# A change to a kernel

A Trainium2 kernel in Tile. Each change is traced through the code before it is run; then its result is given, and at the end why.

## The inputs

From the reference program:

~~~python
D_MODEL = 1024
BATCH = 1
SEQ = 512
DEPTH = 2
DEC_BATCH = 1
DEC_SEQ = 32
PAST_LEN = 128
CHUNK = 64
N_MEM = 256
BRANCH = 2 * D_MODEL
MIX_W = 3 * D_MODEL // 2
MEM_W = D_MODEL // 2
MEM_HEADS = 4
MEM_HD = MEM_W // MEM_HEADS
RW_HD = 64
RW_HEADS = MIX_W // RW_HD
LORA = 64
RW_PROJ = 3 * MIX_W + 2 * LORA
RW_IN = RW_PROJ + MEM_W + BRANCH
DF_HD = 64
DF_HEADS = MIX_W // (2 * DF_HD)
DF_VD = 2 * DF_HD
DF_IN = 3 * MIX_W + MEM_W + BRANCH
Q_BLOCK = 128
N_RWKV = (DEPTH + 1) // 2
N_DIFF = DEPTH // 2
EPS = 1e-6
GN_EPS = 64e-5
NEG_INF = -1e30
kernel_name = 'hybrid_rwkv7_diffattn_stream_step'
~~~

The reference program's inputs, by name, type and shape:

~~~text
x_prompt: float32 [1, 512, 1024]
mem_prompt: float32 [1, 256, 1024]
x_sample: float32 [1, 32, 1024]
state_rwkv: float32 [1, 1, 24, 64, 64]
state_shift: float32 [1, 1, 4736]
cache_k: float32 [1, 1, 128, 12, 128]
cache_v: float32 [1, 1, 128, 12, 128]
cache_mem_k: float32 [2, 1, 256, 4, 128]
cache_mem_v: float32 [2, 1, 256, 4, 128]
norm_w: float32 [2, 1024]
mem_norm_w: float32 [2, 1024]
w_mem_k: float32 [2, 1024, 512]
w_mem_v: float32 [2, 1024, 512]
w_out: float32 [2, 2048, 1024]
final_norm_w: float32 [1024]
rw_in: float32 [1, 1024, 7296]
rw_mu: float32 [1, 4736]
rw_w0: float32 [1, 1536]
rw_w_up: float32 [1, 64, 1536]
rw_a0: float32 [1, 1536]
rw_a_up: float32 [1, 64, 1536]
rw_k_k: float32 [1, 1536]
rw_k_a: float32 [1, 1536]
rw_r_k: float32 [1, 24, 64]
rw_ln_w: float32 [1, 1536]
rw_ln_b: float32 [1, 1536]
df_in: float32 [1, 1024, 7168]
df_lq1: float32 [1, 64]
df_lk1: float32 [1, 64]
df_lq2: float32 [1, 64]
df_lk2: float32 [1, 64]
df_subln: float32 [1, 128]
~~~

## The kernel

This version passes the check below. Parts that the changes do not touch are left out, as marked.

~~~python
import math
from contextlib import ExitStack
import concourse.bass as bass
import concourse.tile as tile
from concourse import mybir
from concourse.masks import make_identity
F32 = mybir.dt.float32
F32R = mybir.dt.float32r
BF16 = mybir.dt.bfloat16
I32 = mybir.dt.int32
AF = mybir.ActivationFunctionType
ALU = mybir.AluOpType
AX = mybir.AxisListType
P = 128
D = 1024
KT = D // P
TP = 512
TS = 32
T = TP + TS
TH = T // 2
MIXW = 1536
NPAIR = MIXW // P
NMEM = 256
MH = 4
RW_PROJ = 3 * MIXW + 128
NPROJ = RW_PROJ // P
EPS = 1e-6
GN_EPS = 64e-5
KAPPA = 0.5 * math.exp(-0.5)
LAM_INIT = 0.8 - 0.6 * math.exp(-0.3)
NCL = 3
NBLK = 34
CW = 9 * 65
CU = 8 * 65 + 33
class Trunk:
    def __init__(self, ctx, tc, a, outs):
        self.ctx, self.tc, self.nc, self.a, self.o = ctx, tc, tc.nc, a, outs
    def pool(self, name, bufs, space=None, ctx=None):
        kw = {} if space is None else {"space": space}
        return (ctx or self.ctx).enter_context(self.tc.tile_pool(name=name, bufs=bufs, **kw))
    def rsqrt(self, y, x, pool, tag):
        nc = self.nc
        t = pool.tile(list(y.shape), F32, tag=tag, name=tag)
        nc.vector.tensor_scalar(y.bitcast(I32), x.bitcast(I32), -0.5, float(0x5F3759DF), ALU.mult, ALU.add)
        for _ in range(3):
            nc.vector.scalar_tensor_tensor(t[:], y, -0.5, y, ALU.mult, ALU.mult)
            nc.vector.tensor_tensor(t[:], t[:], x, ALU.mult)
            nc.vector.scalar_tensor_tensor(y, t[:], 1.5, y, ALU.add, ALU.mult)
    def consts(self):
        nc, a = self.nc, self.a
        c = self.pool("const", 1)
        self.c = c
        self.ident = c.tile([P, P], F32, name="ident")
        make_identity(nc, self.ident[:])
        pA = c.tile([P, P], F32, name="pA")
        pB = c.tile([P, P], F32, name="pB")
        self.PA = c.tile([P, P], F32, name="PA")
        self.PB = c.tile([P, P], F32, name="PB")
        rows = [("rw_mu", NPROJ), ("rw_w0", 12), ("rw_a0", 12), ("rw_k_k", 12), ("rw_k_a", 12)]
        r0 = 0
        for name, n in rows:
            nc.sync.dma_start(pA[r0 : r0 + n, :], a[name][0].rearrange("(j p) -> j p", p=P))
            r0 += n
        nc.sync.dma_start(pA[r0 : r0 + 12, :], a["rw_r_k"][0].rearrange("(j u) d -> j (u d)", u=2))
        r0 += 12
        for name in ("rw_ln_w", "rw_ln_b"):
            nc.sync.dma_start(pA[r0 : r0 + 12, :], a[name][0].rearrange("(j p) -> j p", p=P))
            r0 += 12
        nA = r0
        r0 = 0
        for src, n in (
            (a["norm_w"].rearrange("l (j p) -> (l j) p", p=P), 16),
            (a["mem_norm_w"].rearrange("l (j p) -> (l j) p", p=P), 16),
            (a["state_shift"][0, 0].rearrange("(j p) -> j p", p=P), NPROJ),
            (a["df_subln"], 1),
        ):
            nc.sync.dma_start(pB[r0 : r0 + n, :], src)
            r0 += n
        nB = r0
        for src, dst, n in ((pA, self.PA, nA), (pB, self.PB, nB)):
            ps = self.psm.tile([P, 512], F32, tag="m", name="ps_par")
            nc.tensor.transpose(ps[:, :n], src[:n, :], self.ident[:n, :n])
            nc.vector.tensor_copy(dst[:, :n], ps[:, :n])
        PA, PB = self.PA, self.PB
        self.mu = PA[:, 0:37]
        self.kk = PA[:, 61:73]
        self.rk = PA[:, 85:97]
        self.lnw = PA[:, 97:109]
        self.lnb = PA[:, 109:121]
        self.nw = [PB[:, 0:8], PB[:, 8:16]]
        self.mnw = [PB[:, 16:24], PB[:, 24:32]]
        self.subln = PB[:, 69:70]
        dv = c.tile([P, 160], F32, name="dv")
        self.omm = dv[:, 0:37]
        nc.vector.tensor_scalar(self.omm, self.mu, -1.0, 1.0, ALU.mult, ALU.add)
        self.mus = dv[:, 37:74]
        nc.vector.tensor_tensor(self.mus, self.mu, PB[:, 32:69], ALU.mult)
        self.hw0 = dv[:, 74:86]
        self.ha0 = dv[:, 86:98]
        nc.vector.tensor_scalar(dv[:, 74:98], PA[:, 37:61], 0.5, None, ALU.mult)
        self.nkk = dv[:, 98:110]
        nc.vector.tensor_scalar(self.nkk, self.kk, -1.0, None, ALU.mult)
        self.ka2 = dv[:, 110:122]
        nc.vector.tensor_scalar(self.ka2, PA[:, 73:85], 0.5, None, ALU.mult)
        self.omka = dv[:, 122:134]
        nc.vector.tensor_scalar(self.omka, PA[:, 73:85], -0.5, 1.0, ALU.mult, ALU.add)
        self.subs = dv[:, 134:135]
        nc.vector.tensor_scalar(self.subs, self.subln, 0.5 * (1.0 - LAM_INIT), None, ALU.mult)
    def consts_rwkv(self, c):
        nc, a = self.nc, self.a
        mk = c.tile([P, 4, P], F32, name="mk")
# ... lines 112 to 121 left out
        mks = c.tile([64, 2, 64], F32, name="mks")
# ... lines 123 to 130 left out
        self.hsel = c.tile([P, 2], F32, name="hsel")
# ... lines 132 to 134 left out
        self.hblk = c.tile([P, P], F32, name="hblk")
# ... lines 136 to 138 left out
        self.hs4 = c.tile([20, 5, P], F32R, name="hs4")
        t4 = self.rp.tile([20, 5, P], F32, tag="zr", name="t4", bufs=2)
        u4 = self.rp.tile([20, 5, P], F32, tag="zr", name="u4", bufs=2)
        v4 = self.rp.tile([20, 5, P], F32, tag="bk", name="v4", bufs=1)
# ... lines 143 to 147 left out
        self.smask = c.tile([P, CW], BF16, name="smask")
        nc.gpsimd.memset(self.smask[:], 1.0)
        nc.gpsimd.memset(self.smask[:].rearrange("p (c w) -> p c w", w=65)[:, :, 0:1], 0.0)
        self.cumin = c.tile([P, CW], F32, name="cumin")
# ... lines 152 to 154 left out
        self.ui = c.tile([NCL * NBLK, nr, 32], F32, name="ui")
        ii = self.rp.tile([NCL * NBLK, nr, 32], F32, tag="rkv", name="ii", bufs=6)
        cl = c.tile([NCL * NBLK, 1], F32, name="cl")
        nc.gpsimd.iota(cl[:], pattern=[[0, 1]], base=0, channel_multiplier=1, allow_small_or_imprecise_dtypes=True)
        cls = c.tile([NCL * NBLK, 1], F32, name="cls")
        nc.vector.tensor_scalar(cls[:], cl[:], float(NBLK), None, ALU.is_ge)
        for k in range(2, NCL):
            cl2 = c.tile([NCL * NBLK, 1], F32, name=f"cl2{k}")
# ... lines 163 to 167 left out
        self.TT = [c.tile([P, 8, 64], F32, name=f"TT{i}") for i in range(2)]
        for t in self.TT:
            nc.gpsimd.memset(t[:], 0.0)
        self.SB = [[c.tile([P, P], F32, name=f"SB{i}{j}") for j in range(2)] for i in range(2)]
        self.SS = [c.tile([P, P], F32, name=f"SS{i}") for i in range(2)]
# ... lines 173 to 175 left out
        self.shc = c.tile([P, 2, NPROJ], F32, name="shc")
    def weights(self, src, c0, n=P):
        nc = self.nc
        raw = self.wp.tile([P, KT, n], F32, tag="raw", name="raw", bufs=3)
        nc.sync.dma_start(raw[:], src[:, c0 : c0 + n].rearrange("(k p) c -> p k c", p=P))
        hi = self.wp.tile([P, KT, n], F32R, tag="whi", name="whi", bufs=2)
        lo = self.wp.tile([P, KT, n], F32R, tag="wlo", name="wlo", bufs=2)
        nc.scalar.copy(hi[:], raw[:])
        nc.vector.tensor_tensor(lo[:], raw[:], hi[:].bitcast(F32), ALU.subtract)
        return hi, lo
    def gemm(self, blocks, xs, cols=T):
        nc = self.nc
        ps = self.psg.tile([P, 2, 512], F32, tag="g", name="ps_g")
# ... lines 189 to 199 left out
    def proj(self, src, c0):
        ps = self.gemm([self.weights(src, c0)], [(self.hh, self.hl)])
        return ps[:, :, :TH]
    @staticmethod
    def two(ap):
        return ap.rearrange("p (s c) -> p s c", s=2)
    def load_tokens(self, src, n, pool, ss, col):
        nc = self.nc
        xt = pool.tile([P, D], F32, tag="xt", name="xt", bufs=5)
        nc.sync.dma_start(xt[:n, :], src)
        junk = pool.tile([P, D], F32, tag="junk", name="junk", bufs=2)
        nc.scalar.activation(junk[:n, :], xt[:n, :], AF.Square, accum_out=ss[:n, col : col + 1])
        return xt
    def inputs(self):
        nc, a = self.nc, self.a
        self.xscr = self.dp.tile([KT, P, T], F32, name="xscr")
        with ExitStack() as ctx:
            p = self.pool("inp", 1, ctx=ctx)
            ss = p.tile([P, 7], F32, name="ss")
# ... lines 219 to 222 left out
            rs = p.tile([P, 7], F32, name="rs")
            se = p.tile([P, 7], F32, name="se")
# ... lines 225 to 227 left out
            for i in range(5):
                n = P if i < 4 else TS
                t = p.tile([P, D], F32, tag="xs", name="xs", bufs=5)
                nc.vector.tensor_scalar(t[:n, :], xt[i][:n, :], rs[:n, i : i + 1], None, ALU.mult)
                xs.append(t)
            for k in range(KT):
                ps = self.psg.tile([P, 2, 512], F32, tag="g", name="ps_t")
                px = self.psg.tile([P, 2, 512], F32, tag="g", name="ps_x")
                f = slice(k * P, k * P + P)
                for i in range(5):
# ... lines 238 to 241 left out
                    nc.tensor.transpose(o, xt[i][:n, f], self.ident[:n, :n])
                for s, c0, n in ((0, 0, TP), (1, TP, TS)):
                    hv = self.hh[:, k, c0 : c0 + n]
                    nc.scalar.activation(hv, ps[:, s, :n], AF.Copy, scale=self.nw[0][:, k : k + 1])
                    nc.vector.scalar_tensor_tensor(self.hl[:, k, c0 : c0 + n], ps[:, s, :n], self.nw[0][:, k : k + 1],
                                                   hv.bitcast(F32), ALU.mult, ALU.subtract)
                xo = p.tile([P, T], F32, tag="xo", name="xo", bufs=2)
                nc.scalar.copy(xo[:, :TP], px[:, 0, :])
                nc.scalar.copy(xo[:, TP:], px[:, 1, :TS])
                nc.sync.dma_start(self.xscr[k], xo[:])
            mt = [self.load_tokens(a["mem_prompt"][0, i * P : i * P + P, :], P, p, ss, 5 + i) for i in range(2)]
# ... lines 253 to 255 left out
            for i in range(2):
                t = p.tile([P, D], F32, tag="xs", name="xs", bufs=5)
                nc.vector.tensor_scalar(t[:], mt[i][:], rs[:, 5 + i : 6 + i], None, ALU.mult)
                ms.append(t)
            self.mscr = self.dp.tile([P, KT, NMEM], F32, name="mscr")
            for k in range(0, KT, 2):
                ps = self.psm.tile([P, 512], F32, tag="m", name="ps_mt")
# ... lines 263 to 266 left out
                mo = p.tile([P, 2, NMEM], F32, tag="mo", name="mo", bufs=2)
                nc.scalar.copy(mo[:], ps[:].rearrange("p (j m) -> p j m", j=2))
                nc.sync.dma_start(self.mscr[:, k : k + 2, :], mo[:])
    def shifted(self, j, ps, tag, bufs):
        nc, p = self.nc, self.rp
        raw = p.tile([P, T + 1], F32, tag="raw0", name="raw0", bufs=2)
        nc.gpsimd.memset(raw[:, 0:1], 0.0)
        nc.scalar.copy(self.two(raw[:, 1:]), ps)
        nc.gpsimd.tensor_copy(self.shc[:, :, j : j + 1], raw[:, TP : T + 1 : TS].unsqueeze(2))
        out = p.tile([P, T], F32, tag=tag, name=tag, bufs=bufs)
        nc.gpsimd.tensor_scalar(out[:], raw[:, 1:], self.omm[:, j : j + 1], None, ALU.mult)
        for c0, n in ((0, TP), (TP + 1, TS - 1)):
            nc.vector.scalar_tensor_tensor(out[:, c0 : c0 + n], raw[:, c0 : c0 + n], self.mu[:, j : j + 1],
                                           out[:, c0 : c0 + n], ALU.mult, ALU.add)
        nc.vector.tensor_tensor(out[:, TP : TP + 1], out[:, TP : TP + 1], self.mus[:, j : j + 1], ALU.add)
        return out
    def lora_in(self):
        nc = self.nc
        s = self.shifted(36, self.proj(self.a["rw_in"][0], 36 * P), "psl", 1)
        nc.scalar.activation(s[:64, :], s[:64, :], AF.Tanh)
        self.lora = s
    def rw_proj(self, pr):
        w = self.a["rw_in"][0]
        return [self.shifted(12 * q + pr, self.proj(w, q * MIXW + pr * P), "rkv", 6) for q in range(3)]
    def rw_prep(self, pr, rkv):
        nc, p = self.nc, self.rp
        st = {"pr": pr}
        r, k, v = rkv
        f = slice(pr * P, pr * P + P)
        up = p.tile([P, P], F32, tag="up", name="up", bufs=1)
        nc.sync.dma_start(up[:64, :], self.a["rw_w_up"][0, :, f])
        nc.sync.dma_start(up[64:, :], self.a["rw_a_up"][0, :, f])
        col = lambda t: t[:, pr : pr + 1]
        th = p.tile([P, T], F32, tag="tmp", name="th", bufs=2)
        ta = p.tile([P, T], F32, tag="ta", name="ta", bufs=1)
        for rows, dst, bias in ((slice(0, 64), th, self.hw0), (slice(64, P), ta, self.ha0)):
            for s in range(2):
                h = slice(s * TH, s * TH + TH)
                ps = self.psm.tile([P, 512], F32, tag="m", name="ps_wa")
                nc.tensor.matmul(ps[:, :TH], up[rows, :], self.lora[rows, h], start=True, stop=True)
                nc.scalar.activation(dst[:, h], ps[:, :TH], AF.Tanh, bias=col(bias), scale=0.5)
        ci = self.cumin
        ch = lambda t: t[:, : 8 * 65].rearrange("p (c w) -> p c w", w=65)
        nc.gpsimd.tensor_scalar(ch(ci[:])[:, :, 1:], th[:, :TP].rearrange("p (c w) -> p c w", w=64), 1.0, None, ALU.add)
        nc.gpsimd.tensor_scalar(ci[:, 521:CU], th[:, TP:], 1.0, None, ALU.add)
        cum = p.tile([P, CW], F32, tag="cum", name="cum", bufs=1)
        nc.vector.tensor_tensor_scan(cum[:, :CU], self.smask[:, :CU], ci[:, :CU], 0.0, ALU.mult, ALU.add)
        de = p.tile([P, CW], F32, tag="de", name="de", bufs=1)
        di = cum
        nc.scalar.activation(de[:, :CU], cum[:, :CU], AF.Exp, scale=-KAPPA)
        nc.scalar.activation(di[:, :CU], cum[:, :CU], AF.Exp, scale=KAPPA)
        dl = p.tile([P, 9], F32, tag="dl", name="dl", bufs=2)
        nc.vector.tensor_copy(dl[:, :8], ch(de[:])[:, :, 64])
        nc.vector.tensor_copy(dl[:, 8:9], de[:, CU - 1 : CU])
        st["dl"] = dl
        sq = p.tile([P, T], F32, tag="tmp", name="sq", bufs=2)
        nc.scalar.activation(sq[:], k[:], AF.Square, scale=col(self.kk))
        pss = self.psm.tile([P, 512], F32, tag="m", name="ps_ss")
        for i in range(5):
            n = P if i < 4 else TS
            nc.tensor.matmul(pss[:n, 2 * i : 2 * i + 2], sq[:, i * P : i * P + n], self.hsel[:], start=True, stop=True)
        ks = p.tile([P, 10], F32, tag="ks", name="ks", bufs=2)
# ... lines 329 to 331 left out
        rs = p.tile([P, 20], F32, tag="rs", name="rs", bufs=2)
        self.rsqrt(rs[:, :10], ks[:], p, "nt10")
        rh = p.tile([P, 10], F32R, tag="rh", name="rh", bufs=2)
        nc.vector.tensor_copy(rh[:], rs[:, :10])
        nc.vector.tensor_tensor(rs[:, 10:], rs[:, :10], rh[:].bitcast(F32), ALU.subtract)
        nc.vector.tensor_copy(rs[:, :10], rh[:].bitcast(F32))
        pst = self.psm.tile([P, 512], F32, tag="m", name="ps_rt")
        nc.tensor.transpose(pst[:20, :P], rs[:], self.ident[:])
        r4 = p.tile([20, P], F32R, tag="r4", name="r4", bufs=1)
        nc.scalar.copy(r4[:], pst[:20, :P])
        nk = p.tile([P, T], F32, tag="nk", name="nk", bufs=1)
        for q, c0, n in ((0, 0, TP), (1, TP, TS)):
            psb = self.psm.tile([P, 512], F32, tag="m", name="ps_b")
            for i in range(4) if q == 0 else (4,):
                m = P if i < 4 else TS
                nc.tensor.matmul(psb[:, i % 4 * P : i % 4 * P + m], self.hs4[:, i, :], r4[:, :m], start=True, stop=True)
            nc.vector.scalar_tensor_tensor(nk[:, c0 : c0 + n], k[:, c0 : c0 + n], col(self.nkk), psb[:, :n],
                                           ALU.mult, ALU.mult)
        kf = p.tile([P, T], F32, tag="tmp", name="kf", bufs=2)
        nc.gpsimd.tensor_scalar(kf[:], ta[:], col(self.ka2), col(self.omka), ALU.mult, ALU.add)
        k2 = k
        nc.vector.tensor_tensor(k2[:], k[:], kf[:], ALU.mult)
        na = p.tile([P, T], F32, tag="tmp", name="na", bufs=2)
        nc.gpsimd.tensor_scalar(na[:], ta[:], -0.5, -0.5, ALU.mult, ALU.add)
        ba = p.tile([P, T], F32, tag="ta", name="ba", bufs=1)
        nc.gpsimd.tensor_tensor(ba[:], nk[:], na[:], ALU.mult)
        zr = p.tile([P, 1088], F32, tag="zr", name="zr", bufs=2)
        bk = p.tile([P, 1088], F32, tag="bk", name="bk", bufs=1)
        st["zr"] = zr
        ch4 = lambda t: t[:, : 8 * 65].rearrange("p (i a w) -> p i a w", a=2, w=65)
        tok = lambda t: t[:, :TP].rearrange("p (i a w) -> p i a w", a=2, w=64)
        quad = lambda t: t[:, :1024].rearrange("p (i q w) -> p i q w", q=4, w=64)
        for dst, z, x, d, o in ((zr, 1, nk, de, 0), (zr, 0, r, de, 1), (bk, 1, ba, di, 1), (bk, 0, k2, di, 1)):
            q = quad(dst[:])
            ov = q[:, :, 1:3, :] if z else q[:, :, 0:4:3, :]
            nc.vector.tensor_tensor(ov, tok(x[:]), ch4(d[:])[:, :, :, o : o + 64], ALU.mult)
            so = 1024 if z else 1056
            nc.vector.tensor_tensor(dst[:, so : so + 32], x[:, TP:], d[:, 520 + o : 552 + o], ALU.mult)
        rkk = p.tile([P, T], F32, tag="tmp", name="rkk", bufs=2)
        nc.vector.scalar_tensor_tensor(rkk[:], r[:], col(self.rk), k2[:], ALU.mult, ALU.mult)
        bv = p.tile([P, T], F32, tag="bv", name="bv", bufs=2)
        for s in range(2):
            h = slice(s * TH, s * TH + TH)
            psq = self.psm.tile([P, 512], F32, tag="m", name="ps_q")
            nc.tensor.matmul(psq[:, :TH], self.hblk[:], rkk[:, h], start=True, stop=True)
            nc.vector.tensor_tensor(bv[:, h], psq[:, :TH], v[:, h], ALU.mult)
        nc.gpsimd.tensor_scalar(bv[:], bv[:], col(self.lnb), None, ALU.add)
        st["bv"] = bv
        at = p.tile([P, 2, 2, 4, P], F32, tag="at", name="at", bufs=2)
        ats = p.tile([64, 2, 64], F32, tag="ats", name="ats", bufs=2)
        st["at"], st["ats"] = at, ats
        for q in range(2):
            ps = [self.psm.tile([P, 4, P], F32, tag="m", name="ps_at") for _ in range(2)]
# ... lines 385 to 390 left out
            for h in range(2):
                nc.vector.tensor_tensor(at[:, q, h], ps[h][:], self.mk[:], ALU.mult)
        ps = [self.psm.tile([P, 512], F32, tag="m", name="ps_ats") for _ in range(2)]
        for h in range(2):
# ... lines 395 to 397 left out
        bt = [p.tile([P, 4, P], F32, tag="bt", name="bt", bufs=3) for _ in range(2)]
        sv = [p.tile([P, 4, P], F32, tag="sv", name="sv", bufs=3) for _ in range(2)]
        bt.append(p.tile([P, 1, P], F32, tag="bts", name="bts", bufs=2))
        sv.append(p.tile([P, 1, P], F32, tag="svs", name="svs", bufs=2))
        st["bt"], st["sv"] = bt, sv
        for q in range(2):
            ps = self.psm.tile([P, 512], F32, tag="m", name="ps_bt")
# ... lines 405 to 408 left out
        ps = self.psm.tile([P, 512], F32, tag="m", name="ps_bts")
        nc.tensor.transpose(ps[:64, :P], bk[:, 1024:1088], self.ident[:])
        nc.tensor.transpose(ps[:64, P : 2 * P], v[:, TP - 32 :], self.ident[:])
        nc.scalar.copy(bt[2][:64, 0, :], ps[:64, :P])
        nc.scalar.copy(sv[2][32:64, 0, :], ps[32:64, P : 2 * P])
        ps = self.psm.tile([P, 512], F32, tag="m", name="ps_v")
# ... lines 415 to 420 left out
        m3 = p.tile([NCL * NBLK, 32, 32], F32, tag="bk", name="m3", bufs=1)
        u3 = p.tile([NCL * NBLK, self.nr, 32], F32, tag="u3", name="u3", bufs=1)
        sc1 = self.dp.tile([NBLK, 32, 32], F32, tag="sc1", name="sc1", bufs=2)
        sc2 = self.dp.tile([NBLK, 32, 32], F32, tag="sc2", name="sc2", bufs=2)
        for e in range(2):
            for b in range(2):
                o = (64 if e == 0 else 0) + 32 * b
                n = (e * 2 + b) * 8
                nc.sync.dma_start(sc1[n : n + 8].rearrange("b s t -> s b t"),
                                  at[o : o + 32].rearrange("p q h c t -> p (q h c) t")[:, e:16:2, o : o + 32])
        nc.sync.dma_start(sc1[32:34].rearrange("h s t -> s h t"), ats[:32, :, :32])
        for q in range(NCL):
            nc.sync.dma_start(m3[q * NBLK : (q + 1) * NBLK], sc1[:])
        nc.gpsimd.tensor_copy(u3[:], self.ui[:])
        tm = p.tile([NCL * NBLK, self.nr, 32], F32, tag="tm", name="tm", bufs=1)
        for kx in range(31):
            n = kx // NCL + 1
            wd = 31 - kx
            sh = [NCL * NBLK, n, wd]
            nc.vector.tensor_tensor(tm[:, :n, :wd], u3[:, :n, kx : kx + 1].to_broadcast(sh),
                                    m3[:, kx : kx + 1, kx + 1 :].to_broadcast(sh), ALU.mult)
            nc.vector.tensor_tensor(u3[:, :n, kx + 1 :], u3[:, :n, kx + 1 :], tm[:, :n, :wd], ALU.add)
        for q in range(NCL):
            n = len(range(q, 32, NCL))
            nc.sync.dma_start(sc2[:, q : 32 : NCL, :], u3[q * NBLK : (q + 1) * NBLK, :n, :])
        tt = self.TT[pr % 2]
        tts = p.tile([32, 2, 32], F32, tag="tts", name="tts", bufs=2)
        st["tt"], st["tts"] = tt, tts
        t1 = p.tile([P, 8, 32], F32, tag="t1", name="t1b", bufs=1)
        wm = p.tile([P, 8, 32], F32, tag="wm", name="wm", bufs=1)
        for e in range(2):
            o = 64 if e == 0 else 0
            for b in range(2):
                n = (e * 2 + b) * 8
                nc.sync.dma_start(tt[o + 32 * b : o + 32 * b + 32, :, 32 * b : 32 * b + 32],
                                  sc2[n : n + 8].rearrange("b s t -> s b t"))
        nc.sync.dma_start(tts[:], sc2[32:34].rearrange("h s t -> s h t"))
        ps = self.psm.tile([P, 512], F32, tag="m", name="ps_w1")
        for e in range(2):
            o = 64 if e == 0 else 0
            nc.vector.transpose(t1[o : o + 32], tt[o : o + 32, :, :32])
            for b in range(8):
                nc.tensor.matmul(ps[o + 32 : o + 64, b * 32 : b * 32 + 32],
                                 at[o : o + 32, b // 4, b // 2 % 2, b % 2 * 2 + e, o + 32 : o + 64], t1[o : o + 32, b, :],
                                 start=True, stop=True)
            nc.scalar.copy(wm[o + 32 : o + 64], ps[o + 32 : o + 64, :256].rearrange("p (b c) -> p b c", b=8))
        ps = self.psm.tile([P, 512], F32, tag="m", name="ps_w2")
        for e in range(2):
            o = 64 if e == 0 else 0
            for b in range(8):
                nc.tensor.matmul(ps[o : o + 32, b * 32 : b * 32 + 32], wm[o + 32 : o + 64, b, :],
                                 tt[o + 32 : o + 64, b, 32:64], start=True, stop=True)
            nc.scalar.copy(tt[o : o + 32, :, 32:64], ps[o : o + 32, :256].rearrange("p (b c) -> p b c", b=8))
        return st
    def rw_chain(self, st):
        nc, p, pr = self.nc, self.rp, st["pr"]
        zr, bt, sv, at, tt, dl = (st[n] for n in ("zr", "bt", "sv", "at", "tt", "dl"))
        yt = p.tile([P, 5, P], F32, tag="yt", name="yt", bufs=2)
        st["yt"] = yt
        nc.gpsimd.memset(yt[:, 4, :], 0.0)
        def chunk(c, zo, ro, vo, L, zcol, rcol, S, Snew, A, Ti, Tz, first, yout):
            n = 2 * L
            cv, cb = sv[c // 4][:, c % 4, :], bt[c // 4][:, c % 4, :]
            ps = self.psc.tile([P, 4, P], F32, tag="c", name="ps_c")
# ... lines 485 to 491 left out
            rhs = p.tile([P, P], F32, tag="rhs", name="rhs", bufs=3)
            rows = zs if first else slice(0, n)
            nc.scalar.copy(rhs[rows, :], ps[rows, 0, :])
            for h in range(2):
# ... lines 496 to 499 left out
            for h in range(2):
                hc = slice(64 * h, 64 * h + 64)
                d = dl[hc, c : c + 1]
                if first:
                    nc.vector.tensor_scalar(Snew[hc, hc], ps[hc, 2, hc], d, None, ALU.mult)
                else:
                    nc.vector.scalar_tensor_tensor(Snew[hc, hc], ps[hc, 2, hc], d, Tz[hc, hc], ALU.mult, ALU.add)
            for h in range(2):
# ... lines 508 to 513 left out
        SB = self.SB[pr % 2]
        for c in range(8):
# ... lines 516 to 520 left out
            if c:
                sd = p.tile([P, P], F32, tag="sd", name="sd", bufs=3)
                nc.vector.tensor_scalar(sd[:], S[:], dl[:, c : c + 1], None, ALU.mult)
            chunk(c, zo, ro, ro, 64, c * P, None, S, Sn, lambda h: at[:, c // 4, h, c % 4, :],
                  lambda h: tt[zo : zo + 64, c // 4 * 4 + h * 2 + c % 4 // 2, :], sd, c == 0, yt[ro : ro + 64, i, :])
        self.state_out(SB[0], self.o[2][0, 0, 2 * pr : 2 * pr + 2])
        sl = self.SS[pr % 2]
        for h in range(2):
            nc.sync.dma_start(sl[64 * h : 64 * h + 64, 64 * h : 64 * h + 64], self.a["state_rwkv"][0, 0, 2 * pr + h])
        ps = self.psc.tile([P, 4, P], F32, tag="c", name="ps_si")
        nc.tensor.transpose(ps[:, 0, :], sl[:], self.ident[:])
        S = p.tile([P, P], F32, tag="ssi", name="ssi", bufs=2)
        nc.vector.tensor_copy(S[:], ps[:, 0, :])
        sd = p.tile([P, P], F32, tag="sd", name="sds", bufs=3)
        nc.vector.tensor_scalar(sd[:], S[:], dl[:, 8:9], None, ALU.mult)
        ats, tts = st["ats"], st["tts"]
        chunk(8, 0, 32, 32, 32, 1024, None, S, sl, lambda h: ats[:, h, :], lambda h: tts[:, h, :], sd, False,
              yt[32:64, 4, :])
        self.state_out(sl, self.o[8][0, 0, 2 * pr : 2 * pr + 2])
    def state_out(self, S, dst):
        nc, p = self.nc, self.rp
        ps = self.psc.tile([P, 4, P], F32, tag="c", name="ps_so")
        nc.tensor.transpose(ps[:, 0, :], S[:], self.ident[:])
        so = p.tile([P, 64], F32, tag="so", name="so", bufs=2)
        for h in range(2):
            hc = slice(64 * h, 64 * h + 64)
            nc.scalar.copy(so[hc, :], ps[hc, 0, hc])
        nc.sync.dma_start(dst.rearrange("h v k -> (h v) k"), so[:])
    def gate(self, src, c0, p):
        nc = self.nc
        ps = self.proj(src, c0)
        th = p.tile([P, T], F32, tag="gth", name="gth", bufs=1)
        nc.scalar.activation(self.two(th[:]), ps, AF.Tanh, scale=0.5)
        sg = p.tile([P, T], F32, tag="sg", name="sg", bufs=self.sgb)
        nc.vector.scalar_tensor_tensor(self.two(sg[:]), self.two(th[:]), 1.0, ps, ALU.add, ALU.mult)
        return sg
    def put(self, g, o, p):
        nc = self.nc
        oh = p.tile([P, T], F32R, tag="oh", name="oh", bufs=1)
        ol = p.tile([P, T], F32R, tag="ol", name="ol", bufs=1)
        nc.scalar.copy(oh[:], o[:])
        nc.vector.tensor_tensor(ol[:], o[:], oh[:].bitcast(F32), ALU.subtract)
        nc.sync.dma_start(self.oscr[0][g // 8][:, g % 8, :], oh[:].bitcast(F32))
        nc.sync.dma_start(self.oscr[1][g // 8][:, g % 8, :], ol[:].bitcast(F32))
    def rw_finish(self, st):
        nc, p, pr = self.nc, self.rp, st["pr"]
        yt, bv = st["yt"], st["bv"]
        y = yt[:].rearrange("p i (h v) -> p (i h) v", h=2)
        s = p.tile([P, 3, 10], F32, tag="gs", name="gs", bufs=1)
        nc.vector.tensor_reduce(s[:, 0, :], y, AX.X, ALU.add)
        nc.vector.tensor_scalar(s[:, 0, :], s[:, 0, :], 1.0 / 64, None, ALU.mult)
        sh = [P, 10, 64]
        nc.vector.tensor_tensor(y, y, s[:, 0, :].unsqueeze(2).to_broadcast(sh), ALU.subtract)
        sq = self.gp.tile([P, 10, 64], F32, tag="gth", name="gsq", bufs=1)
        nc.scalar.activation(sq[:], y, AF.Square)
        nc.vector.tensor_reduce(s[:, 1, :], sq[:], AX.X, ALU.add)
        nc.vector.tensor_scalar(s[:, 1, :], s[:, 1, :], 1.0 / 64, GN_EPS, ALU.mult, ALU.add)
        self.rsqrt(s[:, 2, :], s[:, 1, :], p, "nt10")
        nc.vector.tensor_tensor(y, y, s[:, 2, :].unsqueeze(2).to_broadcast(sh), ALU.mult)
        for q, c0, n in ((0, 0, TP), (1, TP, TS)):
            ps = self.psm.tile([P, 512], F32, tag="m", name="ps_y")
            if q == 0:
                for i in range(4):
                    nc.tensor.transpose(ps[:, i * P : i * P + P], yt[:, i, :], self.ident[:])
            else:
                nc.tensor.transpose(ps[:, :TS], yt[32:64, 4, :], self.ident[32:64, 32:64])
            nc.vector.scalar_tensor_tensor(bv[:, c0 : c0 + n], ps[:, :n], self.lnw[:, pr : pr + 1], bv[:, c0 : c0 + n],
                                           ALU.mult, ALU.add)
        sg = self.gate(self.a["rw_in"][0], RW_PROJ + 512 + pr * P, self.gp)
        nc.vector.scalar_tensor_tensor(sg[:], sg[:], 0.5, bv[:], ALU.mult, ALU.mult)
        self.put(pr, sg, self.gp)
    def mem_kv(self, i, p):
        nc, a = self.nc, self.a
        mh = p.tile([P, KT, NMEM], F32R, tag="mmh", name="mmh", bufs=1)
        ml = p.tile([P, KT, NMEM], F32R, tag="mml", name="mml", bufs=1)
        for k in range(KT):
            m = p.tile([P, NMEM], F32, tag="mmr", name="mmr", bufs=2)
# ... lines 598 to 601 left out
        mk = p.tile([P, MH, NMEM], F32, tag="memk", name="memk", bufs=1)
        mv = p.tile([P, 2, MH, P], F32, tag="memv", name="memv", bufs=1)
        for kind, src, out in ((0, a["w_mem_k"][i], self.o[6][i, 0]), (1, a["w_mem_v"][i], self.o[7][i, 0])):
            tok = mv if kind else p.tile([P, 2, MH, P], F32, tag="memt", name="memt", bufs=1)
            for h in range(MH):
                hi, lo = self.weights(src, h * P)
                ps = self.psm.tile([P, 512], F32, tag="m", name="ps_mk")
# ... lines 609 to 613 left out
                if kind:
                    t = p.tile([P, NMEM], F32, tag="memx", name="memx", bufs=2)[:]
# ... lines 616 to 618 left out
                ps = self.psm.tile([P, 512], F32, tag="m", name="ps_mkt")
# ... lines 620 to 625 left out
    def softmax(self, ps, n, p, tag, bufs):
        nc = self.nc
        rows, maps = ps.shape[0], ps.shape[1]
        nm = p.tile([P, 4], F32, tag="snm", name="snm", bufs=3)
        rs = p.tile([P, 4], F32, tag="srs", name="srs", bufs=3)
        nc.vector.tensor_reduce(nm[:rows, :maps], ps, AX.X, ALU.max, negate=True)
        pt = p.tile([P, maps, 512 if maps == 2 else NMEM], F32, tag=tag, name=tag, bufs=bufs)
        for m in range(maps):
            nc.scalar.activation(pt[:rows, m, :n], ps[:, m, :], AF.Exp, bias=nm[:rows, m : m + 1],
                                 accum_out=rs[:rows, m : m + 1])
        nc.vector.reciprocal(rs[:rows, :maps], rs[:rows, :maps])
        return pt, rs
    def mem_attention(self, i, w, cq, cg, mk, mv, p):
        nc, a = self.nc, self.a
        cv = p.tile([P, 2, MH, P], F32, tag="cmv", name="cmv", bufs=1)
        ck = p.tile([P, MH, NMEM], F32, tag="cmk", name="cmk", bufs=1)
        ct = p.tile([P, 2, MH, P], F32, tag="memt", name="cmt", bufs=1)
# ... lines 643 to 645 left out
        for h in range(0, MH, 2):
            ps = self.psm.tile([P, 512], F32, tag="m", name="ps_ck")
# ... lines 648 to 652 left out
        for h in range(MH):
            ps = self.proj(w, cq + h * P)
            q = p.tile([P, T], F32, tag="mq", name="mq", bufs=MH)
            nc.scalar.mul(self.two(q[:]), ps, P ** -0.5)
            qs.append(q)
        pss = self.psm.tile([P, 512], F32, tag="m", name="ps_ms")
# ... lines 659 to 663 left out
        ps = self.psm.tile([P, 512], F32, tag="m", name="ps_mst")
        for j in range(2):
            nc.tensor.transpose(ps[:, j * P : j * P + P], pt[:, 0, j * P : j * P + P], self.ident[:])
        sT = p.tile([P, 2, P], F32, tag="msT", name="msT", bufs=1)
        nc.scalar.copy(sT[:], ps[:, :256].rearrange("p (j c) -> p j c", j=2))
        for h in range(MH):
            pT = p.tile([P, 2, TP], F32, tag="mpT", name="mpT", bufs=1)
            for t in range(4):
                ps = self.psm.tile([P, 512], F32, tag="m", name="ps_mm")
# ... lines 673 to 675 left out
                ps = self.psm.tile([P, 512], F32, tag="m", name="ps_mt2")
# ... lines 677 to 679 left out
            po = self.psg.tile([P, 2, 512], F32, tag="g", name="ps_mo")
# ... lines 681 to 685 left out
            o = p.tile([P, T], F32, tag="mo2", name="mo2", bufs=1)
            for q, c0, n in ((0, 0, TP), (1, TP, TS)):
                nc.vector.scalar_tensor_tensor(o[:, c0 : c0 + n], sg[:, c0 : c0 + n], 0.5, po[:, q, :n], ALU.mult, ALU.mult)
            self.put(12 + h, o, self.gp)
    def w_out(self, i, p, consume):
        nc = self.nc
        oh = [p.tile([P, KT, T], F32R, name=f"oh{i}{q}") for q in range(2)]
        ol = [p.tile([P, KT, T], F32R, name=f"ol{i}{q}") for q in range(2)]
        for q in range(2):
            for k in range(KT):
                nc.sync.dma_start(oh[q][:, k, :].bitcast(F32), self.oscr[0][q][:, k, :])
                nc.sync.dma_start(ol[q][:, k, :].bitcast(F32), self.oscr[1][q][:, k, :])
        w = self.a["w_out"][i]
        for k in range(KT):
            blocks = [self.weights(w[q * D : (q + 1) * D, :], k * P) for q in range(2)]
            ps = self.gemm(blocks, [(oh[q], ol[q]) for q in range(2)])
            consume(k, ps[:, :, :TH])
    def layer0(self):
        nc, o = self.nc, self.o
        self.oscr = [[self.dp.tile([P, KT, T], F32, name=f"oscr0{u}{q}") for q in range(2)] for u in range(2)]
        with ExitStack() as ctx:
            self.gp = self.pool("gate0", 1, ctx=ctx)
            self.sgb = 1
            with ExitStack() as c2:
                self.rp = self.pool("rw", 1, ctx=c2)
                self.consts_rwkv(self.pool("rwc", 1, ctx=c2))
                self.lora_in()
                rkv = [self.rw_proj(0), self.rw_proj(1)]
                st = self.rw_prep(0, rkv[0])
                old = None
                for pr in range(NPAIR):
                    self.rw_chain(st)
                    if old:
                        self.rw_finish(old)
                    nx = self.rw_prep(pr + 1, rkv[pr + 1]) if pr + 1 < NPAIR else None
                    if pr + 2 < NPAIR:
                        rkv.append(self.rw_proj(pr + 2))
                    old, st = st, nx
                self.rw_finish(old)
                ps = self.psm.tile([P, 512], F32, tag="m", name="ps_sh")
                so = self.rp.tile([NPROJ, 2, P], F32, name="sho")
# ... lines 727 to 731 left out
            with ExitStack() as c2:
                mp = self.pool("mem0", 1, ctx=c2)
                mk, mv = self.mem_kv(0, mp)
                self.mem_attention(0, self.a["rw_in"][0], RW_PROJ, RW_PROJ + 512 + MIXW, mk, mv, mp)
        self.x1 = self.xpool.tile([P, KT, T], F32, name="x1")
        with ExitStack() as ctx:
            p = self.pool("wo0", 1, ctx=ctx)
            def consume(k, ps):
                x = p.tile([P, T], F32, tag="xr", name="xr", bufs=2)
                nc.sync.dma_start(x[:], self.xscr[k])
                nc.vector.tensor_tensor(self.two(self.x1[:, k, :]), ps, self.two(x[:]), ALU.add)
            self.w_out(0, p, consume)
            ones = p.tile([P, P], F32, name="ones")
            nc.gpsimd.memset(ones[:], 1.0)
            pss = self.psg.tile([P, 2, 512], F32, tag="g", name="ps_n1")
            for k in range(KT):
                sq = p.tile([P, T], F32, tag="sqn", name="sqn", bufs=2)
# ... lines 749 to 751 left out
            me = p.tile([P, T], F32, name="me")
            rs = p.tile([P, T], F32, name="rsn")
            nc.vector.tensor_scalar(self.two(me[:]), pss[:, :, :TH], 1.0 / D, EPS, ALU.mult, ALU.add)
            self.rsqrt(rs[:], me[:], p, "ntT")
            for k in range(KT):
                h = p.tile([P, T], F32, tag="hn", name="hn", bufs=2)
# ... lines 758 to 760 left out
    def layer1(self):
        nc, a, o = self.nc, self.a, self.o
        w = a["df_in"][0]
        self.oscr = [[self.dp.tile([P, KT, T], F32, name=f"oscr1{u}{q}") for q in range(2)] for u in range(2)]
        with ExitStack() as ctx:
            self.gp = self.pool("gate1", 1, ctx=ctx)
            self.sgb = 5
            with ExitStack() as c2:
                p = self.pool("df", 1, ctx=c2)
                lam = p.tile([P, 4, 64], F32, name="lam")
                for j, n in enumerate(("df_lq1", "df_lk1", "df_lq2", "df_lk2")):
                    nc.sync.dma_start(lam[:, j, :], a[n].to_broadcast([P, 64]))
                lp = p.tile([P, 2, 64], F32, name="lp")
                nc.vector.tensor_tensor(lp[:], lam[:, 0:4:2, :], lam[:, 1:4:2, :], ALU.mult)
                ls = p.tile([P, 4], F32, name="ls")
# ... lines 776 to 779 left out
                sel = p.tile([1, P], BF16, name="msel")
                nc.vector.memset(sel[:], 0.0)
                nc.vector.memset(sel[:, :64], 1.0)
                neg = p.tile([1, 64], BF16, name="mneg")
                nc.vector.memset(neg[:], -1e30)
                cv = p.tile([P, 12, P], F32, name="cv")
                nc.sync.dma_start(cv[:], a["cache_v"][0, 0])
                ck = p.tile([P, 12, P], F32, name="ck")
# ... lines 788 to 796 left out
            def consume(k, ps):
                x = self.x1[:, k, :]
                nc.vector.tensor_tensor(self.two(x), ps, self.two(x), ALU.add)
            self.w_out(1, p, consume)
        with ExitStack() as ctx:
            p = self.pool("fin", 1, ctx=ctx)
            fw = p.tile([P, D], F32, name="fw")
            nc.sync.dma_start(fw[:], a["final_norm_w"].unsqueeze(0).to_broadcast([P, D]))
            for i in range(5):
                n = P if i < 4 else TS
                ps = self.psg.tile([P, 2, 512], F32, tag="g", name="ps_f")
# ... lines 808 to 810 left out
                ss = p.tile([P, 3], F32, tag="fss", name="fss", bufs=2)
                y = p.tile([P, D], F32, tag="fy", name="fy", bufs=2)
# ... lines 813 to 820 left out
    def diff_group(self, hg, w, p, nlam, sel, neg, ck, cv):
        nc, o = self.nc, self.o
        ckT = p.tile([P, 4, P], F32, tag="ckT", name="ckT", bufs=1)
        ps = self.psm.tile([P, 512], F32, tag="m", name="ps_ckT")
# ... lines 825 to 827 left out
        vs = p.tile([TS, 2, 4, P], F32, tag="vs", name="vs", bufs=1)
        pss = self.psg.tile([P, 2, 512], F32, tag="s", name="ps_ss", bufs=1) if False else None
        ssb = p.tile([P, 2, 160], F32, tag="ssb", name="ssb", bufs=1)
        on, sgs = [], []
        ss = p.tile([P, 3, 16], F32, tag="oss", name="oss", bufs=1)
        for j in range(4):
            h = 4 * hg + j
            q = p.tile([P, T], F32, tag="q", name="q", bufs=2)
            k = p.tile([P, T], F32, tag="k", name="k", bufs=2)
            v = p.tile([P, T], F32, tag="v", name="v", bufs=1)
# ... lines 838 to 840 left out
            kt = p.tile([P, 4, P], F32, tag="kt", name="kt", bufs=1)
            vt = p.tile([P, 4, P], F32, tag="vt", name="vt", bufs=2)
            for x, t, n in ((k, kt, 4), (v, vt, 5)):
                ps = self.psm.tile([P, 512], F32, tag="m", name="ps_kv")
# ... lines 845 to 848 left out
            ps = self.psm.tile([P, 512], F32, tag="m", name="ps_kvs")
# ... lines 850 to 852 left out
            ps = self.psg.tile([P, 2, 512], F32, tag="g", name="ps_sc")
# ... lines 854 to 861 left out
            ot = p.tile([P, 4, P], F32, tag="ot", name="ot", bufs=4)
            on.append(ot)
            for t in range(4):
                n = (t + 1) * P
                S = self.psg.tile([P, 2, 512], F32, tag="g", name="ps_s")
# ... lines 867 to 872 left out
                ps = self.psm.tile([P, 512], F32, tag="m", name="ps_aT")
                for i in range(t + 1):
                    nc.tensor.transpose(ps[:, i * P : i * P + P], pt[:, 0, i * P : i * P + P], self.ident[:])
                aT = p.tile([P, 512], F32, tag="aT", name="aT", bufs=2)
                nc.scalar.copy(aT[:, :n], ps[:, :n])
                po = self.psc.tile([P, 4, P], F32, tag="c", name="ps_o")
# ... lines 879 to 881 left out
                jk = p.tile([P, P], F32, tag="jk", name="jk", bufs=2)
# ... lines 883 to 887 left out
        ps = self.psm.tile([P, 512], F32, tag="m", name="ps_saT")
        nc.tensor.transpose(ps[:, :P], pt[:, 0, :P], self.ident[:])
        nc.tensor.transpose(ps[:TS, P : 2 * P], pt[:, 0, P:160], self.ident[:])
        aT = p.tile([P, 512], F32, tag="aT", name="aTs", bufs=2)
        nc.scalar.copy(aT[:, :P], ps[:, :P])
        nc.scalar.copy(aT[:TS, P : 2 * P], ps[:TS, P : 2 * P])
        po = self.psc.tile([P, 4, P], F32, tag="c", name="ps_os")
# ... lines 895 to 900 left out
        os_ = p.tile([P, P], F32, tag="os", name="os", bufs=1)
        nc.vector.tensor_copy(os_[:], po[:, 0, :])
        s2 = p.tile([P, 3], F32, tag="os2", name="os2", bufs=1)
        jk = p.tile([P, P], F32, tag="jk", name="jks", bufs=2)
# ... lines 905 to 908 left out
        psT = self.psc.tile([P, 4, P], F32, tag="c", name="ps_osT")
        nc.tensor.transpose(psT[:, 0, :], os_[:], self.ident[:])
        oT = p.tile([P, P], F32, tag="osT", name="osT", bufs=1)
# ... lines 912 to 914 left out
        for j in range(4):
            for t in range(4):
                nc.vector.tensor_scalar(on[j][:, t, :], on[j][:, t, :], ss[:, 2, 4 * j + t : 4 * j + t + 1], None, ALU.mult)
            ps = self.psm.tile([P, 512], F32, tag="m", name="ps_oT")
# ... lines 919 to 921 left out
            y = p.tile([P, T], F32, tag="yo", name="yo", bufs=1)
            nc.vector.scalar_tensor_tensor(y[:, :TP], ps[:], self.subs, sg[:, :TP], ALU.mult, ALU.mult)
            nc.vector.tensor_tensor(y[:, TP:], oT[:, 32 * j : 32 * j + 32], sg[:, TP:], ALU.mult)
            self.put(4 * hg + j, y, self.gp)
    def combine(self, pt, rs, n, nlam):
        nc = self.nc
        nc.vector.tensor_tensor(rs[:, 1:2], rs[:, 1:2], nlam, ALU.mult)
        nc.vector.tensor_scalar(pt[:, 1, :n], pt[:, 1, :n], rs[:, 1:2], None, ALU.mult)
        nc.vector.scalar_tensor_tensor(pt[:, 0, :n], pt[:, 0, :n], rs[:, 0:1], pt[:, 1, :n], ALU.mult, ALU.add)
    def run(self):
        PS = bass.MemoryType.PSUM
        self.dp = self.pool("scr", 1, space=bass.MemoryType.DRAM)
        self.psg = self.pool("psg", 2, space=PS)
        self.psm = self.pool("psm", 2, space=PS)
        self.psc = self.pool("psc", 2, space=PS)
        self.consts()
        hp = self.pool("h", 1)
        self.hh = hp.tile([P, KT, T], F32R, name="hh")
        self.hl = hp.tile([P, KT, T], F32R, name="hl")
        self.wp = self.pool("w", 1)
        self.inputs()
        self.xpool = hp
        self.layer0()
        self.layer1()
def tile_kernel(tc, *args):
    with ExitStack() as ctx:
        Trunk(ctx, tc, dict(zip(_INS, args)), args[len(_INS):]).run()
_INS = ['x_prompt', 'mem_prompt', 'x_sample', 'state_rwkv', 'state_shift', 'cache_k', 'cache_v', 'cache_mem_k',
# ... lines 950 to 952 left out
_OUTS = [(1, 512, 1024), (1, 32, 1024), (1, 1, 24, 64, 64), (1, 1, 4736), (1, 1, 512, 12, 128), (1, 1, 512, 12, 128),
         (2, 1, 256, 4, 128), (2, 1, 256, 4, 128), (1, 1, 24, 64, 64), (1, 1, 4736), (1, 1, 32, 12, 128),
         (1, 1, 32, 12, 128)]
def kernel(**inputs):
# ... lines 957 to 961 left out
    for name in _INS:
        v = _np.ascontiguousarray(inputs[name])
        arrays[f"in_{name}_dram"] = v
        args.append(nc.dram_tensor(f"in_{name}_dram", v.shape, mybir.dt.from_np(v.dtype), kind="ExternalInput").ap())
    for i, shape in enumerate(_OUTS):
        args.append(nc.dram_tensor(f"out_{i}_dram", shape, F32, kind="ExternalOutput").ap())
# ... lines 968 to 972 left out
~~~

## The check

Each version is built for the chip and then run in the instruction-level simulator with its race detector on. The run must end, and the outputs must be finite and agree with the reference within bounds. A version can fail by a data race, a semaphore race, a deadlock, NaN or inf, wrong values, a read of memory that it has not written, or a refusal by the build. The simulator fills memory that was never written with NaN and refuses most reads of bytes that still belong to an earlier tile. Tile gives a tile its slot at its first write; tiles of one tag take their slots in the order in which the code first writes them, while other ready work may be reordered; a deadlock over slots is found when the kernel is built.

## Change 1, to the kernel above

~~~diff
--- before.py
+++ after.py
@@ -274,7 +274,7 @@
         nc.scalar.copy(self.two(raw[:, 1:]), ps)
         nc.gpsimd.tensor_copy(self.shc[:, :, j : j + 1], raw[:, TP : T + 1 : TS].unsqueeze(2))
         out = p.tile([P, T], F32, tag=tag, name=tag, bufs=bufs)
-        nc.gpsimd.tensor_scalar(out[:], raw[:, 1:], self.omm[:, j : j + 1], None, ALU.mult)
+        nc.gpsimd.tensor_scalar(out[:], raw[:, 1:], self.omm[:, j : j + 1], 0.0, ALU.mult, ALU.add)
         for c0, n in ((0, TP), (TP + 1, TS - 1)):
             nc.vector.scalar_tensor_tensor(out[:, c0 : c0 + n], raw[:, c0 : c0 + n], self.mu[:, j : j + 1],
                                            out[:, c0 : c0 + n], ALU.mult, ALU.add)
@@ -307,8 +307,8 @@
                 nc.scalar.activation(dst[:, h], ps[:, :TH], AF.Tanh, bias=col(bias), scale=0.5)
         ci = self.cumin
         ch = lambda t: t[:, : 8 * 65].rearrange("p (c w) -> p c w", w=65)
-        nc.gpsimd.tensor_scalar(ch(ci[:])[:, :, 1:], th[:, :TP].rearrange("p (c w) -> p c w", w=64), 1.0, None, ALU.add)
-        nc.gpsimd.tensor_scalar(ci[:, 521:CU], th[:, TP:], 1.0, None, ALU.add)
+        nc.gpsimd.tensor_scalar(ch(ci[:])[:, :, 1:], th[:, :TP].rearrange("p (c w) -> p c w", w=64), 1.0, 1.0, ALU.mult, ALU.add)
+        nc.gpsimd.tensor_scalar(ci[:, 521:CU], th[:, TP:], 1.0, 1.0, ALU.mult, ALU.add)
         cum = p.tile([P, CW], F32, tag="cum", name="cum", bufs=1)
         nc.vector.tensor_tensor_scan(cum[:, :CU], self.smask[:, :CU], ci[:, :CU], 0.0, ALU.mult, ALU.add)
         de = p.tile([P, CW], F32, tag="de", name="de", bufs=1)
@@ -375,7 +375,7 @@
             psq = self.psm.tile([P, 512], F32, tag="m", name="ps_q")
             nc.tensor.matmul(psq[:, :TH], self.hblk[:], rkk[:, h], start=True, stop=True)
             nc.vector.tensor_tensor(bv[:, h], psq[:, :TH], v[:, h], ALU.mult)
-        nc.gpsimd.tensor_scalar(bv[:], bv[:], col(self.lnb), None, ALU.add)
+        nc.gpsimd.tensor_scalar(bv[:], bv[:], 1.0, col(self.lnb), ALU.mult, ALU.add)
         st["bv"] = bv
         at = p.tile([P, 2, 2, 4, P], F32, tag="at", name="at", bufs=2)
         ats = p.tile([64, 2, 64], F32, tag="ats", name="ats", bufs=2)
@@ -421,7 +421,6 @@
         m3 = p.tile([NCL * NBLK, 32, 32], F32, tag="bk", name="m3", bufs=1)
         u3 = p.tile([NCL * NBLK, self.nr, 32], F32, tag="u3", name="u3", bufs=1)
         sc1 = self.dp.tile([NBLK, 32, 32], F32, tag="sc1", name="sc1", bufs=2)
-        sc2 = self.dp.tile([NBLK, 32, 32], F32, tag="sc2", name="sc2", bufs=2)
         for e in range(2):
             for b in range(2):
                 o = (64 if e == 0 else 0) + 32 * b
@@ -431,15 +430,21 @@
         nc.sync.dma_start(sc1[32:34].rearrange("h s t -> s h t"), ats[:32, :, :32])
         for q in range(NCL):
             nc.sync.dma_start(m3[q * NBLK : (q + 1) * NBLK], sc1[:])
+        st["m3"], st["u3"] = m3, u3
+        return st
+    def rw_invert(self, st):
+        nc, p, pr = self.nc, self.rp, st["pr"]
+        m3, u3, at = st["m3"], st["u3"], st["at"]
+        sc2 = self.dp.tile([NBLK, 32, 32], F32, tag="sc2", name="sc2", bufs=2)
         nc.gpsimd.tensor_copy(u3[:], self.ui[:])
         tm = p.tile([NCL * NBLK, self.nr, 32], F32, tag="tm", name="tm", bufs=1)
         for kx in range(31):
             n = kx // NCL + 1
             wd = 31 - kx
             sh = [NCL * NBLK, n, wd]
-            nc.vector.tensor_tensor(tm[:, :n, :wd], u3[:, :n, kx : kx + 1].to_broadcast(sh),
+            nc.gpsimd.tensor_tensor(tm[:, :n, :wd], u3[:, :n, kx : kx + 1].to_broadcast(sh),
                                     m3[:, kx : kx + 1, kx + 1 :].to_broadcast(sh), ALU.mult)
-            nc.vector.tensor_tensor(u3[:, :n, kx + 1 :], u3[:, :n, kx + 1 :], tm[:, :n, :wd], ALU.add)
+            nc.gpsimd.tensor_tensor(u3[:, :n, kx + 1 :], u3[:, :n, kx + 1 :], tm[:, :n, :wd], ALU.add)
         for q in range(NCL):
             n = len(range(q, 32, NCL))
             nc.sync.dma_start(sc2[:, q : 32 : NCL, :], u3[q * NBLK : (q + 1) * NBLK, :n, :])
@@ -455,7 +460,7 @@
                 nc.sync.dma_start(tt[o + 32 * b : o + 32 * b + 32, :, 32 * b : 32 * b + 32],
                                   sc2[n : n + 8].rearrange("b s t -> s b t"))
         nc.sync.dma_start(tts[:], sc2[32:34].rearrange("h s t -> s h t"))
-        ps = self.psm.tile([P, 512], F32, tag="m", name="ps_w1")
+        ps = self.psx.tile([P, 512], F32, tag="x", name="ps_w1")
         for e in range(2):
             o = 64 if e == 0 else 0
             nc.vector.transpose(t1[o : o + 32], tt[o : o + 32, :, :32])
@@ -464,14 +469,13 @@
                                  at[o : o + 32, b // 4, b // 2 % 2, b % 2 * 2 + e, o + 32 : o + 64], t1[o : o + 32, b, :],
                                  start=True, stop=True)
             nc.scalar.copy(wm[o + 32 : o + 64], ps[o + 32 : o + 64, :256].rearrange("p (b c) -> p b c", b=8))
-        ps = self.psm.tile([P, 512], F32, tag="m", name="ps_w2")
+        ps = self.psx.tile([P, 512], F32, tag="x", name="ps_w2")
         for e in range(2):
             o = 64 if e == 0 else 0
             for b in range(8):
                 nc.tensor.matmul(ps[o : o + 32, b * 32 : b * 32 + 32], wm[o + 32 : o + 64, b, :],
                                  tt[o + 32 : o + 64, b, 32:64], start=True, stop=True)
             nc.scalar.copy(tt[o : o + 32, :, 32:64], ps[o : o + 32, :256].rearrange("p (b c) -> p b c", b=8))
-        return st
     def rw_chain(self, st):
         nc, p, pr = self.nc, self.rp, st["pr"]
         zr, bt, sv, at, tt, dl = (st[n] for n in ("zr", "bt", "sv", "at", "tt", "dl"))
@@ -711,17 +715,21 @@
                 self.consts_rwkv(self.pool("rwc", 1, ctx=c2))
                 self.lora_in()
                 rkv = [self.rw_proj(0), self.rw_proj(1)]
-                st = self.rw_prep(0, rkv[0])
-                old = None
+                sts = [self.rw_prep(0, rkv[0])]
+                self.rw_invert(sts[0])
+                sts.append(self.rw_prep(1, rkv[1]))
+                rkv.append(self.rw_proj(2))
                 for pr in range(NPAIR):
-                    self.rw_chain(st)
-                    if old:
-                        self.rw_finish(old)
-                    nx = self.rw_prep(pr + 1, rkv[pr + 1]) if pr + 1 < NPAIR else None
+                    self.rw_chain(sts[pr])
+                    if pr:
+                        self.rw_finish(sts[pr - 1])
+                    if pr + 1 < NPAIR:
+                        self.rw_invert(sts[pr + 1])
                     if pr + 2 < NPAIR:
-                        rkv.append(self.rw_proj(pr + 2))
-                    old, st = st, nx
-                self.rw_finish(old)
+                        sts.append(self.rw_prep(pr + 2, rkv[pr + 2]))
+                    if pr + 3 < NPAIR:
+                        rkv.append(self.rw_proj(pr + 3))
+                self.rw_finish(sts[-1])
                 ps = self.psm.tile([P, 512], F32, tag="m", name="ps_sh")
                 so = self.rp.tile([NPROJ, 2, P], F32, name="sho")
                 for q in range(2):
@@ -932,7 +940,8 @@
         PS = bass.MemoryType.PSUM
         self.dp = self.pool("scr", 1, space=bass.MemoryType.DRAM)
         self.psg = self.pool("psg", 2, space=PS)
-        self.psm = self.pool("psm", 2, space=PS)
+        self.psm = self.pool("psm", 1, space=PS)
+        self.psx = self.pool("psx", 1, space=PS)
         self.psc = self.pool("psc", 2, space=PS)
         self.consts()
         hp = self.pool("h", 1)
~~~

### Trace

1. The diff, hunk by hunk.
   - `shifted`: the Pool multiply gains a second op, add 0.0. It touches `out` and `raw`.
   - `rw_prep`: two writes into `ci` become x*1.0+1.0.
   - `rw_prep`: the `lnb` add on `bv` becomes x*1.0+lnb.
   - `rw_prep` now ends after the DMAs into `m3` and stores `m3` and `u3` in `st`. `sc2` moves.
   - New `rw_invert`: it holds the `u3` copy, the 31-step loop (now on Pool), the `sc2` DMAs, and the `tt`/`tts` work.
   - `ps_w1` and `ps_w2` move from `psm` tag "m" to `psx` tag "x".
   - `layer0`: prep now runs two pairs ahead of chain, and invert one pair ahead.
   - `run`: `psm` goes from 2 buffers to 1, and `psx` is added with 1.

2. Do the two-op forms change values or break an engine rule? Each is `tensor_scalar` on Pool with SBUF operands only (`raw`, `th`, `bv`, `dv`/`PA` columns). Multiplying by 1.0 and adding 0.0 leave finite values equal. `ch(ci[:])[:, :, 1:]` keeps its shape, 8 by 64. Nothing here touches PSUM.

3. PSUM size. `psg` has 2 slots of [P, 2, 512] fp32, which is 4 banks. `psm` has 1, `psx` 1 and `psc` 2. The total is 8 banks, exactly the 8 that the Trainium skill's PSUM page gives, so the allocation fits.

4. The Pool loop. The operands are `tm`, `u3` and `m3`, all SBUF. At kx=0: n=1, wd=31. At kx=15: n=6, wd=16. At kx=30: n=11, wd=1. The partition count is 102, and each op reads only its own partitions of the previous output, so no Q7 core reads another core's partitions. The broadcast operands start at partition 0. The loop closes.

5. Names. `st["m3"]`, `st["u3"]` and `st["at"]` are set before `rw_invert` reads them. `u3` is first written by `nc.gpsimd.tensor_copy(u3[:], self.ui[:])` inside `rw_invert`. `st["tt"], st["tts"] = tt, tts` stays in the moved body, and chain(pr) follows invert(pr). `self.TT[pr % 2]` for pair 2 is rewritten in invert(2), which comes after chain(0) and chain(1) in the code. `psx` is created before any use.

6. Two tag "m" tiles at once with one slot: `ps = [self.psm.tile([P, 4, P], F32, tag="m", name="ps_at") for _ in range(2)]`. The matmuls that fill them are in left-out lines. The reader `nc.vector.tensor_tensor(at[:, q, h], ps[h][:], self.mk[:], ALU.mult)` takes one tile at a time. Can ps[0] be completed, read and released before ps[1] is first written? On the printed lines nothing makes the read of ps[0] depend on ps[1], and ready work may be reordered. No failure is shown here; the rest is unseen.

7. The new order of calls, by hand:
   - Before the loop: prep(0), invert(0), prep(1), proj(2).
   - pr=0: chain(0), no finish, invert(1), prep(2), proj(3).
   - pr=1: chain(1), finish(0), invert(2), prep(3), proj(4).
   - pr=6: chain(6), finish(5), invert(7), prep(8), proj(9).
   - pr=11: chain(11), finish(10), and then finish(11) after the loop.

   So prep(k+2) now stands before finish(k). Before the change, prep(2) came at pr=1, after finish(0).

8. Slots of state that lives from prep to chain.
   - `zr`, `at`, `ats`, `dl`, `bts` and `svs` have bufs=2. prep(2) takes the third tile after chain(0), the last user of pair 0, so these fit.
   - `yt` has bufs=2: yt(2) is taken in chain(2), after finish(0).
   - Tag "bk" has bufs=1. It passes from bk(1) to m3(1), whose reader invert(1) stands before prep(2), so it closes.

9. `bt` and `sv` have bufs=3 and each prep takes two. prep(0) and prep(1) need four before chain(0). The second tile of prep(1) needs the first tile of pair 0, which is read by `cv, cb = sv[c // 4][:, c % 4, :], bt[c // 4][:, c % 4, :]` in chunks 0 to 3 of chain(0). Does that close a cycle? Chain(0) draws its PSUM from `psc` tag "c", and its visible SBUF tags are "yt", "rhs" and "sd". Its input `tt` comes from invert(0) through `psx`. None of these needs the stalled prep(1). Chain(0) can therefore be scheduled ahead and release the tile, leaving a stall on the printed lines.

10. `bv = p.tile([P, T], F32, tag="bv", name="bv", bufs=2)` lives longer: `st["bv"] = bv` is read in `rw_finish`. prep(0) fills slot 0 and prep(1) fills slot 1. prep(2), at pr=0, wants a third. bv(0) is last accessed in finish(0), at pr=1, by `nc.vector.scalar_tensor_tensor(bv[:, c0 : c0 + n], ps[:, :n], self.lnw[...], bv[...], ...)` and then by the multiply into `sg`. Three are wanted and two exist.

11. Can finish(0) be pulled ahead, as chain(0) could in step 9? Its `yt` comes from chain(0), which is available. But its bv access also needs `ps = self.psm.tile([P, 512], F32, tag="m", name="ps_y")`. Tag "m" tiles are first written in code order, and prep(2) stands ahead of finish(0). In prep(2), `psq` for s=0 is a tag "m" tile. Its reader is `nc.vector.tensor_tensor(bv[:, h], psq[:, :TH], v[:, h], ALU.mult)`, which is the first write of bv(2).

12. The cycle: first write of bv(2) waits for bv(0)'s slot. bv(0)'s release waits for finish(0)'s reads. Those reads wait for `ps_y`. `ps_y` waits its turn in tag "m", behind psq(0), psq(1), `ps_at` and the rest of prep(2). psq(0) is freed only by the first write of bv(2). With one "m" slot, psq(0) alone fills the pool. Reordering cannot break it, since each edge is a data dependence, a slot or the tag order. Even two "m" slots would fill with psq(0) and psq(1), both read by writes to the blocked bv(2).

13. Remaining places. `rkv` has bufs=6: proj(3) follows prep(2), which also reads r, k and v of pair 2, and the tiles of pairs 0 and 1 end in their own preps. `gth` and `sg` in `gp` are used by finish only during this phase. The other "m" users in printed code take one tile at a time, except the `ps_ats` pair, whose use is partly left out.

14. Ranking. The `bv` cycle is certain on every schedule and would be met while the kernel is built, before any value is computed. The `bt`/`sv` shortage and the paired "m" tiles are weaker suspicions, and would end in the same kind of failure. No race or wrong value was found ahead of them. The forecast is a slot deadlock, found at prep(2) in the first trip of the loop.

Verdict before the run: it deadlocks (chance of passing: 4 in 100).

### Result

The version deadlocked.

~~~text
DeadlockException: Deadlock detected!
Tile yt_2953 (needed by I-2954, InstMemset from kernel.py::484) is waiting for a slot of tag 'yt' (without tag= or offset=, a tile's tag is its name) of pool 'rw' (bufs=2); all of that tag's slots are held by yt_1560, yt_2209.
Tile up_3334 (needed by I-3335, InstDMACopy from kernel.py::297) is waiting for a slot of tag 'up' (without tag= or offset=, a tile's tag is its name) of pool 'rw' (bufs=1); all of that tag's slots are held by up_2590.
Tile ks_4113 (needed by I-4114, InstMemset from kernel.py::329) is waiting for a slot of tag 'ks' (without tag= or offset=, a tile's tag is its name) of pool 'rw' (bufs=2); all of that tag's slots are held by ks_2625, ks_3369.
Tile ps_q_1938 (needed by I-1939, InstMatmult from kernel.py::376) is waiting for a slot of tag 'm' of pool 'psm' (bufs=1); all of that tag's slots are held by ps_q_1935.
Tile bv_1934 (needed by I-1937, InstTensorTensor from kernel.py::377) is waiting for a slot of tag 'bv' (without tag= or offset=, a tile's tag is its name) of pool 'rw' (bufs=2); all of that tag's slots are held by bv_1285, bv_998.
Tile u3_2751 (needed by I-3219, InstTensorCopy from kernel.py::439) is waiting for a slot of tag 'u3' (without tag= or offset=, a tile's tag is its name) of pool 'rw' (bufs=1); all of that tag's slots are held by u3_2007.
Tile raw0_3624 (needed by I-3625, InstMemset from kernel.py::273) is waiting for a slot of tag 'raw0' (without tag= or offset=, a tile's tag is its name) of pool 'rw' (bufs=2); all of that tag's slots are held by raw0_2944, raw0_3560.
Tile rkv_2948 (needed by I-2949, InstTensorScalarPtr from kernel.py::277) is waiting for a slot of tag 'rkv' (without tag= or offset=, a tile's tag is its name) of pool 'rw' (bufs=6); all of that tag's slots are held by rkv_1555, rkv_2076, rkv_2140, rkv_2204, rkv_2820, rkv_2884.
[cut]
~~~

## Trying a fix

Steps 10 to 12 found it: bv_1934, prep(2)'s tile, finds both slots held by bv_998 and bv_1285; ps_q_1935 holds the one "m" slot. The printed message is cut. The repair must place finish(0) before prep(2), without another SBUF slot.

~~~diff
--- before.py
+++ after.py
@@ -722,6 +722,5 @@
                 for pr in range(NPAIR):
                     self.rw_chain(sts[pr])
-                    if pr:
-                        self.rw_finish(sts[pr - 1])
+                    self.rw_finish(sts[pr])
                     if pr + 1 < NPAIR:
                         self.rw_invert(sts[pr + 1])
@@ -730,5 +729,4 @@
                     if pr + 3 < NPAIR:
                         rkv.append(self.rw_proj(pr + 3))
-                self.rw_finish(sts[-1])
                 ps = self.psm.tile([P, 512], F32, tag="m", name="ps_sh")
                 so = self.rp.tile([NPROJ, 2, P], F32, name="sho")
~~~

Now finish(k) releases bv(k) before prep(k+2), and its ps_y precedes that prep in tag "m". No slot or byte is added. The second bt and sv tiles of prep(2) must still wait for chunks 0 to 3 of chain(1), which needs only psc and invert(1), so they should close. Left-out "m" users and the nearly full SBUF remain the risk, a modest one: prep(1) got past its ps_at and ps_bt tiles with one slot. Chance of passing: 83 in 100.

The patched version passed the check.

The run confirms that finishing pair k before prep(k+2) cures the `bv` cycle; it was not run on a chip. It gives up the lag that let chain(k+1) precede finish(k). Another way out, which the try ruled out for itself, is a third `bv` slot: it also breaks the cycle if SBUF has room. "needs only psc and invert(1)" omits chain(1)'s SBUF tags and prep(1)'s tiles. "nearly full SBUF" rests partly on left-out lines.

## Why change 1 failed

The deciding rule comes from the check's stated slot rule and the code: tiles of one tag take slots in written order, and a slot returns only after its tile's last access. Here that access, the multiply into `sg` in `rw_finish`, waits for the update of `bv` that reads `ps_y`, and `ps_y` stands behind the blocked prep's tiles in tag "m". Before the change, the same two `bv` buffers were protected because prep(2) stood after finish(0).

On a chip. The build stops while the instructions are being ordered, so no program exists and nothing reaches a chip.

The trace in hindsight. Steps 10 to 12 decided it and hold. One detail of step 9 is false: the printed SBUF tags of `rw_chain` and `state_out` also include "ssi" and "so". Neither is taken in a prep on the printed lines, so the step's conclusion stands.

Recounted: 4+1+1+2 = 8 banks, 3 × 34 = 102 partitions, n=6 and wd=16 at kx=15, n=11 and wd=1 at kx=30.

Steps 6 and 9 rested partly on left-out lines. The first result shows that prep(1) got past both doubts, since tag "m" had reached the `psq` tiles of prep(2). The patched version keeps `bt` and `sv` at three buffers and "m" at one slot, and meets no deadlock. The claim in step 12 that two "m" slots would also fill is not run, but follows from both `psq` readers writing the same `bv` tile.

To carry over. When a software pipeline is deepened so that a producer runs ahead of an older pair's finish, count for each tile passed through `st` how many pairs are live up to its last access. Then check whether that access, or anything it waits for, needs a tile of any tag, in PSUM or SBUF, whose slots the blocked producer holds or whose earlier tiles in code order the blocked producer has still to write.
